# A change to a kernel

A Trainium2 kernel in Tile for eight cores. Each change is traced through the code before it is run; then its result is given, and at the end why.

## The inputs

From the reference program:

~~~python
D_MODEL = 1024
BATCH = 1
SEQ = 1024
DEPTH = 1
MIX_WIDTH = D_MODEL
ATT_WIDTH = MIX_WIDTH // 2
GMLP_WIDTH = MIX_WIDTH - ATT_WIDTH
ATT_HEAD_DIM = 64
N_ATT_HEADS = ATT_WIDTH // ATT_HEAD_DIM
N_GMLP_GROUPS = 8
GMLP_GROUP_DIM = GMLP_WIDTH // N_GMLP_GROUPS
CHUNK = 128
Q_BLOCK = 128
D_FF = 2816
CONV_WIDTH = 3
EPS = 1e-6
Q_END = ATT_WIDTH
K_END = 2 * ATT_WIDTH
V_END = 3 * ATT_WIDTH
U_END = V_END + GMLP_WIDTH
G_END = U_END + GMLP_WIDTH
IN_COLS = G_END + N_ATT_HEADS
kernel_name = "fox_gmlp_convffn_hybrid"
_drawn_inputs = setup_float32
def setup_float32(seed: int = 0) -> dict:
    key = jax.random.key(0)
    ks = jax.random.split(key, 16)
    f32 = jnp.float32
    x = jax.random.normal(ks[0], (BATCH, SEQ, D_MODEL), f32)
    norm_mix_g = 1.0 + 0.02 * jax.random.normal(ks[1], (DEPTH, D_MODEL), f32)
    w_in = jax.random.normal(ks[2], (DEPTH, D_MODEL, IN_COLS), f32) * D_MODEL ** -0.5
    b_forget = 2.0 + 0.5 * jax.random.normal(ks[3], (DEPTH, N_ATT_HEADS), f32)
    gmlp_norm_g = 1.0 + 0.02 * jax.random.normal(ks[4], (DEPTH, GMLP_WIDTH), f32)
    w_spatial = jax.random.normal(ks[5], (DEPTH, N_GMLP_GROUPS, CHUNK, CHUNK), f32) * CHUNK ** -0.5
    b_spatial = 1.0 + 0.1 * jax.random.normal(ks[6], (DEPTH, N_GMLP_GROUPS, CHUNK), f32)
    w_out = jax.random.normal(ks[7], (DEPTH, MIX_WIDTH, D_MODEL), f32) * MIX_WIDTH ** -0.5
    norm_ffn_g = 1.0 + 0.02 * jax.random.normal(ks[8], (DEPTH, D_MODEL), f32)
    w_up = jax.random.normal(ks[9], (DEPTH, D_MODEL, 2 * D_FF), f32) * D_MODEL ** -0.5
    conv_w = jax.random.normal(ks[10], (DEPTH, CONV_WIDTH, 2 * D_FF), f32) * CONV_WIDTH ** -0.5
    conv_b = 0.01 * jax.random.normal(ks[11], (DEPTH, 2 * D_FF), f32)
    w_down = jax.random.normal(ks[12], (DEPTH, D_FF, D_MODEL), f32) * D_FF ** -0.5
    norm_final_g = 1.0 + 0.02 * jax.random.normal(ks[13], (D_MODEL,), f32)
    return {"x": x, "norm_mix_g": norm_mix_g, "w_in": w_in, "b_forget": b_forget,
            "gmlp_norm_g": gmlp_norm_g, "w_spatial": w_spatial, "b_spatial": b_spatial,
            "w_out": w_out, "norm_ffn_g": norm_ffn_g, "w_up": w_up, "conv_w": conv_w,
            "conv_b": conv_b, "w_down": w_down, "norm_final_g": norm_final_g}
def setup_float32(seed=0):
    import zlib
    import numpy as np
    out = dict(_drawn_inputs(seed))
    spreads = {}
    factors = {'norm_mix_g': 3.543,
     'gmlp_norm_g': 8.0,
     'norm_ffn_g': 4.552,
     'conv_b': 22.153,
     'norm_final_g': 7.537}
    for name, (base, spread) in spreads.items():
        noise = np.random.default_rng([zlib.crc32(name.encode()), seed]).standard_normal(out[name].shape)
        drawn = base * np.exp(spread * noise) if base else spread * noise
        out[name] = __import__('jax').numpy.asarray(drawn.astype(out[name].dtype))
    for name, factor in factors.items():
        out[name] = (out[name] * factor).astype(out[name].dtype)
    return out
def setup_inputs():
    return {k: jnp.asarray(v).astype(jnp.bfloat16) for k, v in setup_float32(0).items()}
~~~

## The kernel

This version passes the check below. Parts that the changes do not touch are left out, as marked.

~~~python
import concourse.bass as bass
from concourse import mybir
from concourse.libnrt import PhysicalAddress
from concourse.replica_groups import get_dma_mask_from_physical, logical_to_physical_core_id
from concourse.kernels.custom_comms.mesh import tile_mesh_allgather_device, tile_mesh_alltoall_device
AF = mybir.ActivationFunctionType
ALU = mybir.AluOpType
AX = mybir.AxisListType
BF = mybir.dt.bfloat16
F32 = mybir.dt.float32
G8 = [list(range(8))]
EPS = 1e-6
NEG = -1.0e30
def input_shard_spec():
    eight = ("core_a", "core_b", "hbm")
    return {
        "w_spatial": (None, eight, None, None),
        "b_spatial": (None, eight, None),
        "gmlp_norm_g": (None, eight),
        "b_forget": (None, eight),
    }
def kernel(tc, ins, outs):
# ... lines 23 to 29 left out
    E = mybir.EngineType
    with tc.sbuf_pool(name="sb", bufs=1) as sb, tc.sbuf_pool(name="wk", bufs=2) as wk, tc.psum_pool(
        name="pp", bufs=8
    ) as pp, tc.manual_schedule(engines={E.PE, E.Activation, E.DVE, E.SP}):
        TAGS = {"ps": 4, "nat": 3, "po": 1}
        def ps(dt=F32, shape=(128, 512), tag="ps"):
            return pp.tile(list(shape), dt, tag=tag, name=tag, bufs=TAGS[tag])
        identf = sb.tile([128, 128], F32, name="identf")
        ident = sb.tile([128, 128], BF, name="ident")
        triu = sb.tile([128, 128], F32, name="triu")
        onesf = sb.tile([128, 128], F32, name="onesf")
        onesb = sb.tile([1, 128], BF, name="onesb")
        maskq = sb.tile([128, 128], BF, name="maskq")
        pairs = sb.tile([128, 128], F32, name="pairs")
        quads = sb.tile([128, 128], F32, name="quads")
        epst = sb.tile([128, 1], F32, name="epst")
        mhalf = sb.tile([128, 64], F32, name="mhalf")
        zb = sb.tile([128, 512], BF, name="zb")
        w_in_sb = sb.tile([128, 8, 321], BF, name="w_in_sb", tag="early0")
        w_out_sb = sb.tile([128, 8, 1024], BF, name="w_out_sb")
        w_up_sb = sb.tile([128, 8, 768], BF, name="w_up_sb")
        w_dn_sb = [sb.tile([128, 3, 1024], BF, name=f"wd{r}") for r in range(6)] + [None, None]
        xt = sb.tile([128, 4, 1024], BF, name="xt", tag="early1")
        xrp = sb.tile([128, 512], BF, name="xrp")
        xr = [sb.tile([128, 512], BF, name=f"xr{h}") for h in range(2)]
        rows = sb.tile([8, 128], BF, name="rows")
        rows2 = sb.tile([9, 128], BF, name="rows2")
        prow = sb.tile([1, 1024 + 65], BF, name="prow")
        cw = sb.tile([4, 768], BF, name="cw")
        wsp = sb.tile([128, 128], BF, name="wsp")
        gate = sb.tile([1, 8], BF, name="gate")
        gatef = sb.tile([1, 1], F32, name="gatef")
# ... lines 62 to 78 left out
        def constants():
            nc.gpsimd.affine_select(out=maskq[:], in_=zb[:, 0:128], compare_op=ALU.is_ge, fill=NEG, base=0,
                                    pattern=[[-1, 128]], channel_multiplier=1)
            nc.gpsimd.affine_select(out=triu[:], in_=onesf[:], compare_op=ALU.is_ge, fill=0.0, base=0,
                                    pattern=[[1, 128]], channel_multiplier=-1)
            for m, n in ((pairs, 64), (quads, 32)):
                for a in range(0, 128, n):
                    nc.gpsimd.tensor_copy(m[a:a + n, :].rearrange("p (b f) -> p b f", f=n),
                                          identf[a:a + n, a:a + n].unsqueeze(1).to_broadcast([n, 128 // n, n]))
        def load_xrp():
            for c in range(2):
                nc.sync.dma_start(out=xrp[c * 64:(c + 1) * 64, :],
                                  in_=x[bass.ds(pid * 64 + 512, 64), c * 512:(c + 1) * 512])
        def load_xr(h):
            v = x[bass.ds(pid * 64 + h * 512, 64), :].rearrange("(q p) (c n) -> c p q n", q=2, c=4)
            for c in range(4):
                nc.sync.dma_start(out=xr[h][c * 32:(c + 1) * 32, :].rearrange("p (q n) -> p q n", q=2), in_=v[c])
        w_in_v = w_in.rearrange("(t p) c -> p t c", p=128)
        def load_w_in():
            nc.sync.dma_start(out=w_in_sb[:, :, 320:321], in_=w_in_v[:, :, bass.ds(pid + 2560, 1)])
            for dst, src in ((128, 1536), (192, 2048), (256, 1024), (0, 0), (64, 512)):
                if dst == 192:
                    load_xrp()
                nc.sync.dma_start(out=w_in_sb[:, :, dst:dst + 64], in_=w_in_v[:, :, bass.ds(pid * 64 + src, 64)])
        nc.gpsimd.dma_start(out=prow[:, 0:64], in_=ins["gmlp_norm_g"][:, :])
        nc.gpsimd.dma_start(out=prow[:, 64:65], in_=ins["b_forget"][:, :])
        def late_loads():
            nc.gpsimd.dma_start(out=wsp[:], in_=ins["w_spatial"][0, 0])
            nc.gpsimd.dma_start(out=prow[:, 65:65 + 1024], in_=ins["norm_final_g"][:].unsqueeze(0))
        def load_rows2():
            nc.sync.dma_start(out=rows2[0:8, :], in_=ins["norm_ffn_g"][0].rearrange("(t p) -> t p", p=128))
            nc.sync.dma_start(out=rows2[8:9, :], in_=ins["b_spatial"][0])
        def load_cw():
            for a in range(2):
                nc.sync.dma_start(out=cw[0:3, a * 384:(a + 1) * 384],
                                  in_=ins["conv_w"][0][:, bass.ds(ff0 + a * 2816, 384)])
                nc.sync.dma_start(out=cw[3:4, a * 384:(a + 1) * 384],
                                  in_=ins["conv_b"][0:1, bass.ds(ff0 + a * 2816, 384)])
        def load_w_out(r0, r1):
            for r in range(r0, r1, 4):
                for a in range(2):
                    w_o = w_out[a * 512 + r * 64:a * 512 + r * 64 + 256, :].rearrange("(r p) n -> p r n", p=64)
                    nc.sync.dma_start(out=w_out_sb[a * 64:(a + 1) * 64, r:r + 4], in_=w_o)
        def load_w_up(a):
            w_up_v = w_up.rearrange("(t p) c -> p t c", p=128)
            nc.sync.dma_start(out=w_up_sb[:, :, a * 384:(a + 1) * 384],
                              in_=w_up_v[:, :, bass.ds(ff0 + a * 2816, 384)])
        def load_w_dn(r0, r1):
            for r in range(r0, r1):
                if r >= 6:
                    w_dn_sb[r] = sb.tile([128, 3, 1024], BF, name=f"wd{r}", tag=f"early{r - 6}")
                if r < 7:
                    nc.sync.dma_start(out=w_dn_sb[r][:, 0:2, :],
                                      in_=w_down[r * 384:r * 384 + 256, :].rearrange("(t p) n -> p t n", p=128))
                    nc.sync.dma_start(out=w_dn_sb[r][:, 2, :], in_=w_down[r * 384 + 256:r * 384 + 384, :])
                else:
                    nc.sync.dma_start(out=w_dn_sb[r][:, 2, :], in_=w_down[2688:2816, :])
        def hold(i, ap):
            nc.sync.dma_start(out=gate[:, i:i + 1], in_=ap)
        par = sb.tile([128, 17], F32, name="par")
        bc65 = sb.tile([128, 65], F32, name="bc65")
        wsT = sb.tile([128, 128], BF, name="wsT")
        def params0():
            p0 = ps()
            nc.tensor.matmul(p0[:, 0:8], lhsT=rows[:], rhs=ident[0:8, 0:8], start=True, stop=True)
            nc.vector.tensor_copy(par[:, 0:8], p0[:, 0:8])
        def params1():
            p1 = ps()
            nc.tensor.matmul(p1[:, 0:65], lhsT=onesb[:], rhs=prow[:, 0:65], start=True, stop=True)
            nc.tensor.matmul(p1[:, 65:74], lhsT=rows2[:], rhs=ident[0:9, 0:9], start=True, stop=True)
            nc.vector.tensor_copy(par[:, 8:17], p1[:, 65:74])
            nc.vector.tensor_scalar(bc65[:, 0:64], p1[:, 0:64], 8.0, None, ALU.mult)
            nc.vector.tensor_copy(bc65[:, 64:65], p1[:, 64:65])
            p2 = ps(BF, (128, 1024))
            nc.tensor.transpose(p2[:, 0:128], wsp[:], ident[:])
            nc.vector.tensor_tensor(wsT[:], p2[:, 0:128], triu[:], ALU.mult)
        qa = sb.tile([66, 1024], BF, name="qa")
        ka = sb.tile([66, 1024], BF, name="ka")
        vaug = sb.tile([128, 8, 65], BF, name="vaug")
        uv = sb.tile([128, 8, 128], BF, name="uv")
        z = sb.tile([128, 8], F32, name="z")
        nlf = sb.tile([128, 8], F32, name="nlf")
        pref = sb.tile([128, 9], F32, name="pref")
        chl = sb.tile([128, 8, 2], BF, name="chl")
        mixN = [sb.tile([128, 4, 128], BF, name=f"mixN{h}") for h in range(2)]
        mixT = [sb.tile([128, 512], BF, name=f"mixT{h}") for h in range(2)]
        mixr = [sb.tile([128, 8, 64], BF, name=f"mixr{h}") for h in range(2)]
        h2 = [sb.tile([128, 512], F32, name=f"h2_{h}") for h in range(2)]
        hs0 = sb.tile([128, 512], BF, name="hs0")
        hs = [sb.tile([128, 512], BF, name=f"hsend{h}") for h in range(2)]
        xT = [sb.tile([128, 8, 512], BF, name=f"xT{h}", tag=f"xT{h}") for h in range(2)]
        rsr = [sb.tile([128, 8, 64], F32, name=f"rsr{h}") for h in range(2)]
        hr = [sb.tile([128, 8, 512], BF, name=f"hrecv{h}") for h in range(2)]
        hc = sb.tile([128, 6, 2 + 1024], BF, name="hc")
        acts = [sb.tile([128, 3, 512], BF, name=f"acts{h}") for h in range(2)]
        actr = [sb.tile([128, 8, 3, 64], BF, name=f"actr{h}") for h in range(2)]
        osend = [sb.tile([128, 2, 256], BF, name=f"os{h}") for h in range(2)]
        gfinq = sb.tile([128, 256], BF, name="gfinq")
        cwT = sb.tile([128, 6, 4], F32, name="cwT")
        def fills():
            nc.vector.memset(pref[:, 0:1], 0.0)
            nc.gpsimd.memset(qa[64:66, :], 1.0)
            nc.gpsimd.memset(vaug[:, :, 64:65], 1.0)
            nc.gpsimd.memset(hc[:, :, 0:2], 0.0)
        def rstd(dst, ms):
            nc.scalar.activation(dst, ms, AF.Ln, bias=epst[:])
            nc.scalar.activation(dst, dst, AF.Exp, scale=-0.5)
        def rstd_pool(dst, ms, dim=1):
            nc.vector.tensor_scalar(dst, ms, EPS * dim, None, ALU.add)
            nc.gpsimd.tensor_tensor(dst, dst, mhalf[:, 0:dst.shape[-1]], ALU.pow)
        def mean_sq(src, s1):
            junk = wk.tile([128, 512], BF, name="junk2", tag="junk2")
            nc.scalar.activation(junk[:, 0:src.shape[-1]], src, AF.Square, scale=1.0 / 32, accum_out=s1)
        def row_rstd(s1, pr, act=True):
            p = ps(tag="nat")
            nc.tensor.matmul(p[:, 0:1], lhsT=pr[:], rhs=s1[:], start=True, stop=True)
            s3 = wk.tile([128, 1], F32, name="s3", tag="s3")
            if act:
                rstd(s3[:], p[:, 0:1])
            else:
                rstd_pool(s3[:], p[:, 0:1])
            return s3
        nts = {}
        def nt_hn(key, src, s3):
            nts[key] = wk.tile([128, 512], BF, name="hn", tag="hn")
            nc.vector.tensor_scalar(nts[key][:], src, s3[:], None, ALU.mult)
        def nt_tr(key):
            tp = ps(BF, (128, 4, 2, 64), "nat")
            for d in range(4):
                nc.tensor.transpose(tp[:, d], nts[key][:, d * 128:(d + 1) * 128], ident[:])
            nts[key] = tp
        def nt_ev(key, gain, dst):
            nc.vector.tensor_tensor(dst.rearrange("p (c d f) -> p d c f", c=2, d=4), nts[key][:],
                                    gain.rearrange("p (c d) -> p d c", c=2).unsqueeze(3).to_broadcast(
                                        [128, 4, 2, 64]), ALU.mult)
        def gather(dst, src):
            tile_mesh_allgather_device(tc, dst, src, "R p f -> S p R f", replica_groups=G8)
        xs = {}
        def x_sq(t):
            junk = wk.tile([128, 1024], BF, name="junk4", tag="ptT", bufs=3)
            s1 = wk.tile([128, 1], F32, name="s1x", tag="s1x", bufs=4)
            s3 = wk.tile([128, 1], F32, name="s3x", tag="s3x", bufs=4)
            nc.scalar.activation(junk[:], xt[:, t, :], AF.Square, scale=1.0 / 32, accum_out=s1[:])
            if t == 1:
                rstd_pool(s3[:], s1[:])
            else:
                rstd(s3[:], s1[:])
            xs[t] = s3
        def x_hn(t):
            hn = wk.tile([128, 1024], BF, name="hn4", tag="pt", bufs=3)
            nc.vector.tensor_scalar(hn[:], xt[:, t, :], xs[t][:], None, ALU.mult)
            xs[t] = hn
        def x_tr(t):
            tp = ps(BF, (128, 8, 128))
            for k in range(8):
                nc.tensor.transpose(tp[:, k], xs[t][:, k * 128:(k + 1) * 128], ident[:])
            xs[t] = tp
        def x_ev(t):
            nc.vector.tensor_tensor(xT[0][:, :, t * 128:(t + 1) * 128], xs[t][:],
                                    par[:, 0:8].unsqueeze(2).to_broadcast([128, 8, 128]), ALU.mult)
        def stage0_send(h):
            nt_ev("x", par[:, 0:8], hs0[:])
            tile_mesh_allgather_device(tc, xT[h][:].rearrange("p k (r f) -> p k r f", r=8),
                                       hs0[:].rearrange("p (k f) -> p k f", k=8), "R p k f -> S p k R f",
                                       replica_groups=G8)
        def warm(n, src, tag="ps"):
            p = ps(tag=tag)
            for i in range(n):
                nc.tensor.matmul(p[:], lhsT=zb[:, 0:128], rhs=src, start=(i == 0), stop=(i == n - 1))
        pns = {}
        def nat(h, t, k0=0, k1=8):
            if t % 2 == 0 and k0 == 0:
                pns[h, t // 2] = ps(F32, (128, 2, 193), "nat")
            pn = pns[h, t // 2]
            for kt in range(k0, k1):
                nc.tensor.matmul(pn[:, t % 2, :], lhsT=xT[h][:, kt, t * 128:(t + 1) * 128],
                                 rhs=w_in_sb[:, kt, 128:321], start=(kt == 0), stop=(kt == 7))
        def zadd(h, tt):
            T = 4 * h + 2 * tt
            nc.vector.tensor_scalar(z[:, T:T + 2], pns[h, tt][:, :, 192], bc65[:, 64:65], None, ALU.add)
        def vcopy(h, tts=range(2)):
            for tt in tts:
                T = 4 * h + 2 * tt
                nc.vector.tensor_copy(vaug[:, T:T + 2, 0:64], pns[h, tt][:, :, 128:192])
        def gelu(h, tt):
            T = 4 * h + 2 * tt
            nc.scalar.activation(uv[:, T:T + 2, :], pns[h, tt][:, :, 0:128], AF.Gelu_apprx_tanh)
        def qk(h, k0, k1):
            if k0 == 0:
                pns[h, "q"] = ps()
            for kt in range(k0, k1):
                nc.tensor.matmul(pns[h, "q"][:], lhsT=w_in_sb[:, kt, 0:128], rhs=xT[h][:, kt, :],
                                 start=(kt == 0), stop=(kt == 7))
        def qk_out(h, i):
            cols = slice(h * 512, h * 512 + 512)
            pq = pns[h, "q"]
            if i == 0:
                nc.scalar.mul(qa[0:64, cols], pq[0:64, :], 0.125)
            else:
                nc.scalar.copy(ka[0:64, cols], pq[64:128, :])
        def forget1(h):
            t4 = slice(4 * h, 4 * h + 4)
            ab = wk.tile([128, 4], F32, name="ab", tag="ab")
            ex = wk.tile([128, 4], F32, name="ex", tag="ex")
            ln = wk.tile([128, 4], F32, name="ln", tag="ln")
            mn = wk.tile([128, 4], F32, name="mn", tag="mn")
            nc.vector.tensor_scalar(mn[:], z[:, t4], 0.0, None, ALU.min)
            nc.vector.scalar_tensor_tensor(ab[:], mn[:], 2.0, z[:, t4], ALU.mult, ALU.subtract)
            nc.scalar.activation(ex[:], ab[:], AF.Exp)
            nc.scalar.activation(ln[:], ex[:], AF.Ln, bias=1.0)
            pns[h, "f"] = (ln, mn)
        def forget2(h):
            t4 = slice(4 * h, 4 * h + 4)
            ln, mn = pns[h, "f"]
            nc.vector.tensor_tensor(nlf[:, t4], ln[:], mn[:], ALU.subtract)
            nc.vector.tensor_tensor_scan(pref[:, 4 * h + 1:4 * h + 5], onesf[:, 0:4], nlf[:, t4],
                                         pref[:, 4 * h:4 * h + 1], ALU.mult, ALU.add)
        def forget3(h):
            t4 = slice(4 * h, 4 * h + 4)
            pc = ps()
            nc.tensor.matmul(pc[:, 0:4], lhsT=triu[:], rhs=nlf[:, t4], start=True, stop=False)
            nc.tensor.matmul(pc[:, 0:4], lhsT=onesf[:], rhs=pref[:, t4], start=False, stop=True)
            nc.vector.tensor_copy(chl[:, t4, 0], pc[:, 0:4])
            nc.vector.tensor_tensor(chl[:, t4, 1], pc[:, 0:4], chl[:, t4, 0], ALU.subtract)
        def crow_mm(h):
            pr = ps()
            for t in range(4):
                nc.tensor.matmul(pr[64:66, t * 128:(t + 1) * 128], lhsT=chl[:, 4 * h + t, :], rhs=ident[:],
                                 start=True, stop=True)
            pns[h, "c"] = pr
        def crow_out(h):
            nc.vector.tensor_copy(ka[64:66, h * 512:h * 512 + 512], pns[h, "c"][64:66, :])
        vns = [None, None]
        def gmlp1a_v(h):
            t4 = slice(4 * h, 4 * h + 4)
            sq = wk.tile([128, 4, 64], F32, name="sq", tag="sq")
            nc.gpsimd.tensor_tensor(sq[:], uv[:, t4, 64:128], uv[:, t4, 64:128], ALU.mult)
            sg_ss = wk.tile([128, 4], F32, name="sg_ss", tag="sg_ss")
            nc.vector.reduce_sum(sg_ss[:], sq[:], axis=AX.X)
            pns[h, "ss"] = sg_ss
            vg = wk.tile([128, 4, 64], F32, name="vg", tag="vg")
            nc.gpsimd.tensor_tensor(vg[:], uv[:, t4, 64:128], bc65[:, 0:64].unsqueeze(1).to_broadcast([128, 4, 64]),
                                    ALU.mult)
            pns[h, "vg"] = vg
        def gmlp1a_s(h):
            rs = wk.tile([128, 4], F32, name="sg_rs", tag="sg_rs")
            rstd_pool(rs[:], pns[h, "ss"][:], 64)
            pns[h, "rs"] = rs
        def gmlp1b(h):
            vns[h] = wk.tile([128, 4, 64], BF, name="vn", tag="vn")
            nc.gpsimd.tensor_tensor(vns[h][:], pns[h, "vg"][:],
                                    pns[h, "rs"][:].unsqueeze(2).to_broadcast([128, 4, 64]), ALU.mult)
        def gmlp2(h):
            t4 = slice(4 * h, 4 * h + 4)
            pm = ps(F32, (128, 4, 64), "nat")
            nc.tensor.matmul(pm[:], lhsT=wsT[:], rhs=vns[h][:], start=True, stop=True)
            nc.vector.scalar_tensor_tensor(mixN[h][:, :, 64:128], pm[:], par[:, 16:17], uv[:, t4, 0:64], ALU.add,
                                           ALU.mult)
        pts, ptTs, pos = {}, {}, [None, None]
        def att_s(h, i):
            T = 4 * h + i
            parts = []
            for c in range(h + 1):
                w = 512 if c < h else (i + 1) * 128
                p = ps()
                nc.tensor.matmul(p[:, 0:w], lhsT=qa[:, T * 128:T * 128 + 128], rhs=ka[:, c * 512:c * 512 + w],
                                 start=True, stop=(c < h))
                if c == h:
                    nc.tensor.matmul(p[:, w - 128:w], lhsT=ident[:], rhs=maskq[:], start=False, stop=True)
                parts.append((p, c, w))
            pts[h, i] = parts
        def att_m(h, i, part=None):
            if part in (None, 0):
                pts[h, i, "m"] = wk.tile([128, 2], F32, name="mx", tag="mx", bufs=4)
            mx = pts[h, i, "m"]
            for p, c, w in pts[h, i]:
                if part in (None, c):
                    nc.vector.reduce_max(mx[:, c:c + 1], p[:, 0:w], axis=AX.X, negate=True)
            if h and part in (None, 1):
                nc.vector.tensor_tensor(mx[:, 0:1], mx[:, 0:1], mx[:, 1:2], ALU.min)
        def att_e(h, i):
            pt = wk.tile([128, 1024], BF, name="pt", tag="pt", bufs=3)
            for p, c, w in pts[h, i]:
                nc.scalar.activation(pt[:, c * 512:c * 512 + w], p[:, 0:w], AF.Exp, bias=pts[h, i, "m"][:, 0:1])
            pts[h, i] = pt
        def att_t(h, i):
            n = 4 * h + i + 1
            tp = ps(BF, (128, 1024), "nat" if h else "ps")
            for j in range(n):
                nc.tensor.transpose(tp[:, j * 128:(j + 1) * 128], pts[h, i][:, j * 128:(j + 1) * 128], ident[:])
            pts[h, i] = tp
        def att_c(h, i):
            n = 4 * h + i + 1
            pT = wk.tile([128, 1024], BF, name="ptT", tag="ptT", bufs=3)
            if h and i < 1:
                nc.scalar.copy(pT[:, 0:n * 128], pts[h, i][:, 0:n * 128])
            else:
                nc.vector.tensor_copy(pT[:, 0:n * 128], pts[h, i][:, 0:n * 128])
            ptTs[h, i] = pT
        def att_v(h, i):
            n = 4 * h + i + 1
            if i == 0:
                pos[h] = ps(F32, (128, 4, 65), "po")
            if h and i == 3:
                pos[h] = pos[h], ps(F32, (128, 4, 65), "nat")
            p = pos[h][1] if h and i == 3 else pos[h]
            for j in range(n):
                nc.tensor.matmul(p[:, i, :], lhsT=ptTs[h, i][:, j * 128:(j + 1) * 128], rhs=vaug[:, j, :],
                                 start=(j == 0), stop=(j == n - 1))
        def finish_att(h, t0=0, t1=4):
            p = pos[h] if not isinstance(pos[h], tuple) else pos[h][1 if t0 == 3 else 0]
            rec = wk.tile([128, 4], F32, name="rec", tag="rec")
            nc.vector.reciprocal(rec[:, t0:t1], p[:, t0:t1, 64])
            nc.vector.tensor_tensor(mixN[h][:, t0:t1, 0:64], p[:, t0:t1, 0:64],
                                    rec[:, t0:t1].unsqueeze(2).to_broadcast([128, t1 - t0, 64]), ALU.mult)
        def finish_mix(h, t0=0, t1=4):
            tp = ps(BF, (128, 4, 128))
            for t in range(t0, t1):
                nc.tensor.transpose(tp[:, t, :], mixN[h][:, t, :], ident[:])
            nc.vector.tensor_copy(mixT[h][:].rearrange("p (a b) -> p a b", a=4)[:, t0:t1], tp[:, t0:t1])
        def exchange1(h):
            tile_mesh_alltoall_device(tc, mixr[h][:], mixT[h][:].rearrange("p (s f) -> p s f", s=8),
                                      "R p S f -> S p R f", replica_groups=G8)
        sent = {}
        hns = {}
        s1s, s3s = [None, None], [None, None]
        def stage3_p(h, q):
            return s1s[h][q][:, 0:256] if h else s1s[h][0][:, q * 256:(q + 1) * 256]
        def stage3_x(h):
            s1s[h] = [ps() for _ in range(1 + h)]
            for i, p in enumerate(s1s[h]):
                n = 512 // (1 + h)
                nc.tensor.matmul(p[:, 0:n], lhsT=ident[:], rhs=xr[h][:, i * n:(i + 1) * n], start=True, stop=False)
        def stage3_mm(h, q, r0=0, r1=8):
            for r in range(r0, r1):
                for c in range(4):
                    nc.tensor.matmul(stage3_p(h, q)[c * 32:(c + 1) * 32, :],
                                     lhsT=mixr[h][:, r, q * 32:(q + 1) * 32],
                                     rhs=w_out_sb[:, r, c * 256:(c + 1) * 256], start=False,
                                     stop=(r == 7 and (h == 1 or q == 1)), tile_position=(0, c * 32))
        def stage3_hn(h, q=None):
            if q is None:
                hns[h] = wk.tile([128, 512], BF, name="hn", tag="hn")
                nc.vector.tensor_copy(hns[h][:], s1s[h][0][:])
            else:
                if q == 0:
                    hns[h] = wk.tile([128, 512], BF, name="hn", tag="hn")
                nc.vector.tensor_copy(hns[h][:, q * 256:(q + 1) * 256], stage3_p(h, q))
        def stage3_sq(h):
            s3s[h] = wk.tile([128, 2], F32, name="s12", tag="s12")
            for q in range(2):
                mean_sq(hns[h][:, q * 256:(q + 1) * 256], s3s[h][:, q:q + 1])
        def stage3_h2(h):
            n = 512 // (1 + h)
            for i, p in enumerate(s1s[h]):
                nc.scalar.copy(h2[h][:, i * n:(i + 1) * n], p[:, 0:n])
        def stage3_tr(h, q):
            tp = ps(BF, (128, 2, 4, 32), "nat")
            for j in range(2):
                nc.tensor.transpose(tp[:, j], hns[h][:, q * 256 + j * 128:q * 256 + j * 128 + 128], ident[:])
            nts[h, q] = tp
        def stage3_ev(h, q):
            g = par[:, 8:16].rearrange("p (c j) -> p j c", c=4).unsqueeze(3).to_broadcast([128, 2, 4, 32])
            nc.vector.tensor_tensor(hs[h][:, q * 256:(q + 1) * 256].rearrange("p (j c r) -> p j c r", j=2, c=4),
                                    nts[h, q][:], g, ALU.mult)
        def stage3_rs(h):
            p = ps(tag="nat")
            if h == 0:
                sp = wk.tile([128, 2, 32], F32, name="sp", tag="sp")
                nc.vector.tensor_tensor(sp[:], quads[:, 0:32].unsqueeze(1).to_broadcast([128, 2, 32]),
                                        s3s[h][:].unsqueeze(2).to_broadcast([128, 2, 32]), ALU.mult)
                nc.tensor.matmul(p[:, 0:64], lhsT=onesf[:], rhs=sp[:], start=True, stop=True)
                rsb = p
            else:
                nc.tensor.matmul(p[:, 0:2], lhsT=quads[:], rhs=s3s[h][:], start=True, stop=True)
                rsb = wk.tile([128, 2], F32, name="s32", tag="s32")
                rstd_pool(rsb[:], p[:, 0:2])
            s3s[h] = rsb
        def stage3_rs1(h):
            rsb = wk.tile([128, 64], F32, name="rsb", tag="rsb")
            rstd(rsb[:], s3s[h][:, 0:64])
            s3s[h] = rsb
        def stage3_rs2(h):
            sp = wk.tile([128, 2, 32], F32, name="sp", tag="sp")
            nc.vector.tensor_tensor(sp[0:32], quads[0:32, 0:32].unsqueeze(1).to_broadcast([32, 2, 32]),
                                    s3s[h][0:32].unsqueeze(2).to_broadcast([32, 2, 32]), ALU.mult)
            p = ps(tag="nat")
            nc.tensor.matmul(p[:, 0:64], lhsT=onesf[0:32, :], rhs=sp[0:32], start=True, stop=True)
            rsb = wk.tile([128, 64], F32, name="rsb", tag="rsb")
            nc.vector.tensor_copy(rsb[:], p[:, 0:64])
            s3s[h] = rsb
        def stage3_send(cc, h):
            sent[h] = cc.remote_dma_broadcast_einops(hr[h][:], hs[h][:], remote_sem=cc.sems[0],
                                                             repeat="R p f -> S p R f")
        def stage3_send2(cc, h):
            i1 = cc.remote_dma_broadcast_einops(rsr[h][:], s3s[h][:], remote_sem=cc.sems[1],
                                                repeat="R p f -> S p R f")
            cc.wait_inc(cc.sems[0], sent[h], acquire=[hr[h][:]])
            cc.wait_inc(cc.sems[1], i1, acquire=[rsr[h][:]])
        def conv_params():
            pw = ps()
            for ct in range(6):
                nc.tensor.matmul(pw[:, ct * 4:ct * 4 + 4], lhsT=cw[:, ct * 128:ct * 128 + 128], rhs=ident[0:4, 0:4],
                                 start=True, stop=True)
            nc.vector.tensor_copy(cwT[:].rearrange("p a b -> p (a b)"), pw[:, 0:24])
        def gain_params():
            pg = ps()
            for c in range(4):
                nc.tensor.matmul(pg[c * 32:(c + 1) * 32, 0:256], lhsT=onesb[:, 0:32],
                                 rhs=prow[:, 65 + c * 256:65 + (c + 1) * 256], start=True, stop=True)
            nc.scalar.copy(gfinq[:], pg[:, 0:256])
        ys = {}
        ups = {}
        def up_mm(h, ft, a, k0=0, k1=8):
            c0 = a * 384 + ft * 128
            if k0 == 0:
                ups[h, ft, a] = ps()
            for kt in range(k0, k1):
                nc.tensor.matmul(ups[h, ft, a][:], lhsT=w_up_sb[:, kt, c0:c0 + 128],
                                 rhs=hr[h][:].rearrange("p R (q j c r) -> p c j R q r", q=2, j=2, c=4)[:, kt // 2, kt % 2],
                                 start=(kt == 0), stop=(kt == 7))
        def up_hc(h, ft, a):
            b = 2 + h * 512
            nc.vector.tensor_tensor(hc[:, a * 3 + ft, b:b + 512], ups[h, ft, a][:],
                                    rsr[h][:].rearrange("p r f -> p (r f)"), ALU.mult)
        def up_y0(h, ft, a):
            b = 2 + h * 512
            ct = a * 3 + ft
            y0 = wk.tile([128, 512], BF, name="y0", tag="y0")
            y1 = wk.tile([128, 512], BF, name="y1", tag="y1")
            nc.scalar.activation(y0[:], hc[:, ct, b:b + 512], AF.Identity, scale=cwT[:, ct, 2:3],
                                 bias=cwT[:, ct, 3:4])
            nc.scalar.mul(y1[:], hc[:, ct, b - 1:b + 511], cwT[:, ct, 1:2])
            ys[h, ft, a] = y0, y1
        def up_y12(h, ft, a):
            b = 2 + h * 512
            ct = a * 3 + ft
            y0, y1 = ys[h, ft, a]
            y2 = wk.tile([128, 512], BF, name="y2", tag="y2")
            nc.vector.tensor_scalar(y2[:], hc[:, ct, b - 2:b + 510], cwT[:, ct, 0:1], None, ALU.mult)
            nc.vector.tensor_tensor(y0[:], y0[:], y1[:], ALU.add)
            nc.vector.tensor_tensor(y2[:], y2[:], y0[:], ALU.add)
            ys[h, ft, a] = y2
        early = [(a, k) for a in (1, 0) for k in range(8)]
        def fill(n):
            for a, k in early[:n]:
                up_mm(0, 0, a, k, k + 1)
            del early[:n]
        def up_a(h, ft, a):
            up_mm(h, ft, a)
            up_hc(h, ft, a)
            up_y0(h, ft, a)
        def glu_s(h, ft):
            sl = wk.tile([128, 512], BF, name="sl", tag="sl")
            nc.scalar.activation(sl[:], ys[h, ft, 1][:], AF.Silu)
            ys[h, ft, 1] = sl
        def glu_m(h, ft):
            nc.vector.tensor_tensor(acts[h][:, ft, :], ys[h, ft, 1][:], ys[h, ft, 0][:], ALU.mult)
        def exchange3(h):
            tile_mesh_alltoall_device(tc, actr[h][:], acts[h][:].rearrange("p t (s f) -> p t s f", s=8),
                                      "R p t S f -> S p R t f", replica_groups=G8)
        fin = {}
        def stage5(key, rs=range(8), ts=(0, 1, 2)):
            h, q = key
            if key not in fin:
                fin[key] = ps()
            p = fin[key]
            for r in rs:
                for t in ts:
                    if r == 7 and t < 2:
                        continue
                    for c in range(4):
                        nc.tensor.matmul(p[c * 32:(c + 1) * 32, 0:256], lhsT=actr[h][:, r, t, q * 32:q * 32 + 32],
                                         rhs=w_dn_sb[r][:, t, c * 256:(c + 1) * 256], start=(r == 0 and t == 0),
                                         stop=(r == 7 and t == 2), tile_position=(0, c * 32))
        def stage5_sq(key):
            h, q = key
            h3 = wk.tile([128, 256], F32, name="h3", tag="pt", bufs=3)
            s1 = wk.tile([128, 1], F32, name="s1", tag="s1")
            nc.vector.tensor_tensor(h3[:], fin[key][:, 0:256], h2[h][:, q * 256:(q + 1) * 256], ALU.add)
            mean_sq(h3[:], s1[:])
            fin[key] = (h3, s1)
        def stage5_out(key):
            h, q = key
            h3, s1 = fin[key]
            s3 = row_rstd(s1, quads, h == 1)
            nc.vector.scalar_tensor_tensor(osend[h][:, q, :], h3[:], s3[:], gfinq[:], ALU.mult, ALU.mult)
        arrive = [xT[h][:].rearrange("p r (q n) -> q p r n", q=2) for h in range(2)]
        def send_root(cc, keys):
# ... lines 568 to 579 left out
        def store(key):
            h, q = key
            o = out[h * 512:(h + 1) * 512, :].rearrange("(r q p) (c n) -> q c p r n", q=2, p=32, c=4)[q]
            for c in range(4):
                nc.sync.dma_start(
                    out=o[c], in_=arrive[h][q][c * 32:(c + 1) * 32])
        warm(8, zb[:])
        x_sq(0)
        x_hn(0)
        params0()
        x_tr(0)
        warm(3, zb[:])
        x_sq(1)
        constants()
        late_loads()
        fills()
        load_w_in()
        load_rows2()
        x_sq(2)
        x_ev(0)
        x_hn(1)
        x_tr(1)
        warm(1, zb[:])
        x_sq(3)
        x_hn(2)
        x_tr(2)
        x_ev(1)
        warm(2, zb[:])
        xr1s = wk.tile([128, 1], F32, name="s1", tag="s1")
        mean_sq(xrp[:], xr1s[:])
        x_hn(3)
        x_ev(2)
        nat(0, 0)
        x_tr(3)
        xr1s = row_rstd(xr1s, pairs)
        nc.scalar.preload_act_table_set("gelu_apprx_tanh_and_others")
        nat(0, 1)
        x_ev(3)
        nt_hn("x", xrp[:], xr1s)
        params1()
        nat(0, 2)
        nat(0, 3)
        nt_tr("x")
        gelu(0, 0)
        gelu(0, 1)
        nc.scalar.preload_act_table_set("natural_log_exp_and_others")
        zadd(0, 0)
        zadd(0, 1)
        forget1(0)
        stage0_send(1)
        load_cw()
        load_w_out(0, 4)
        load_xr(0)
        load_xr(1)
        hold(0, hs0[0:1, 0:1])
        load_w_out(4, 8)
        load_w_up(1)
        qk(0, 0, 6)
        forget2(0)
        forget3(0)
        vcopy(0)
        qk(0, 6, 8)
        crow_mm(0)
        qk_out(0, 0)
        qk_out(0, 1)
        crow_out(0)
        conv_params()
        warm(1, zb[:])
        att_s(0, 0)
        att_s(0, 1)
        att_m(0, 0)
        att_e(0, 0)
        att_s(0, 2)
        att_m(0, 1)
        att_e(0, 1)
        att_s(0, 3)
        nat(1, 0)
        att_m(0, 2)
        att_e(0, 2)
        att_m(0, 3)
        att_e(0, 3)
        nat(1, 1)
        gmlp1a_v(0)
        gmlp1a_s(0)
        gmlp1b(0)
        att_t(0, 0)
        att_c(0, 0)
        att_t(0, 1)
        att_c(0, 1)
        nat(1, 2, 0, 4)
        att_v(0, 0)
        att_t(0, 2)
        att_c(0, 2)
        nat(1, 2, 4, 8)
        att_v(0, 1)
        att_t(0, 3)
        att_c(0, 3)
        zadd(1, 0)
        att_v(0, 2)
        nat(1, 3, 0, 4)
        att_v(0, 3)
        gmlp2(0)
        nat(1, 3, 4, 8)
        finish_att(0)
        zadd(1, 1)
        forget1(1)
        qk(1, 0, 2)
        finish_mix(0)
        exchange1(0)
        hold(2, mixT[0][0:1, 0:1])
        hold(1, mixT[0][0:1, 0:1])
        load_w_up(0)
        load_w_dn(0, 1)
        qk(1, 2, 6)
        forget2(1)
        forget3(1)
        nc.scalar.preload_act_table_set("gelu_apprx_tanh_and_others")
        qk(1, 6, 8)
        stage3_x(0)
        stage3_mm(0, 0, 0, 2)
        crow_mm(1)
        qk_out(1, 0)
        qk_out(1, 1)
        crow_out(1)
        gelu(1, 0)
        gelu(1, 1)
        nc.scalar.preload_act_table_set("natural_log_exp_and_others")
        stage3_mm(0, 0, 2, 8)
        stage3_mm(0, 1)
        with tc.collective(replica_groups=G8, shared_outs=[hr[0][:], rsr[0][:]], sems=2) as cc:
            vcopy(1)
            att_s(1, 0)
            stage3_hn(0)
            warm(1, zb[:], "po")
            stage3_tr(0, 0)
            stage3_tr(0, 1)
            att_s(1, 1)
            warm(4, zb[:], "po")
            att_m(1, 0, 0)
            stage3_h2(0)
            stage3_sq(0)
            stage3_ev(0, 0)
            stage3_ev(0, 1)
            stage3_send(cc, 0)
            att_m(1, 0, 1)
            att_e(1, 0)
            att_m(1, 1)
            att_s(1, 2)
            stage3_rs(0)
            att_e(1, 1)
            stage3_rs1(0)
            stage3_send2(cc, 0)
        att_m(1, 2)
        gmlp1a_v(1)
        gmlp1a_s(1)
        gmlp1b(1)
        att_t(1, 0)
        warm(2, zb[:], "po")
        att_c(1, 0)
        att_s(1, 3)
        warm(1, zb[:], "po")
        att_e(1, 2)
        att_m(1, 3)
        att_t(1, 1)
        att_c(1, 1)
        att_e(1, 3)
        nc.scalar.preload_act_table_set("silu_and_others")
        att_v(1, 0)
        att_t(1, 2)
        fill(2)
        att_c(1, 2)
        gmlp2(1)
        att_v(1, 1)
        fill(1)
        att_t(1, 3)
        att_v(1, 2)
        att_c(1, 3)
        finish_att(1, 0, 3)
        fill(4)
        att_v(1, 3)
        finish_mix(1, 0, 3)
        finish_att(1, 3, 4)
# ... lines 762 to 824 left out
            def act_send(i, t0, t1):
                return cc.remote_dma_broadcast_einops(
                    actr[1][:, :, t0:t1, :], acts[1][:, t0:t1, :].rearrange("p t (s f) -> p t s f", s=8),
                    remote_sem=cc.sems[i], rearrange="R p t S f -> S p R t f")
# ... lines 829 to 877 left out
~~~

## The check

Each version is built for the chip and then run in the instruction-level simulator with its race detector on. The run must end, and the outputs must be finite and agree with the reference within bounds. A version can fail by a data race, a semaphore race, a deadlock, NaN or inf, wrong values, a read of memory that it has not written, or a refusal by the build. The simulator fills memory that was never written with NaN and refuses most reads of bytes that still belong to an earlier tile. Tile gives a tile its slot at its first write; tiles of one tag take their slots in the order in which the code first writes them, while other ready work may be reordered; a deadlock over slots is found when the kernel is built.

## Change 1, to the kernel above

~~~diff
--- before.py
+++ after.py
@@ -137,7 +137,8 @@
             nc.sync.dma_start(out=gate[:, i:i + 1], in_=ap)
         par = sb.tile([128, 17], F32, name="par")
         bc65 = sb.tile([128, 65], F32, name="bc65")
-        wsT = sb.tile([128, 128], BF, name="wsT")
+        wsT = sb.tile([128, 2, 128], BF, name="wsT")
+        bsp = sb.tile([128, 2], F32, name="bsp")
         def params0():
             p0 = ps()
             nc.tensor.matmul(p0[:, 0:8], lhsT=rows[:], rhs=ident[0:8, 0:8], start=True, stop=True)
@@ -145,13 +146,18 @@
         def params1():
             p1 = ps()
             nc.tensor.matmul(p1[:, 0:65], lhsT=onesb[:], rhs=prow[:, 0:65], start=True, stop=True)
+            nc.vector.tensor_scalar(bc65[:, 0:64], p1[:, 0:64], 8.0, None, ALU.mult)
+            nc.vector.tensor_copy(bc65[:, 64:65], p1[:, 64:65])
+        def params2():
+            p1 = ps()
             nc.tensor.matmul(p1[:, 65:74], lhsT=rows2[:], rhs=ident[0:9, 0:9], start=True, stop=True)
             nc.vector.tensor_copy(par[:, 8:17], p1[:, 65:74])
-            nc.vector.tensor_scalar(bc65[:, 0:64], p1[:, 0:64], 8.0, None, ALU.mult)
-            nc.vector.tensor_copy(bc65[:, 64:65], p1[:, 64:65])
             p2 = ps(BF, (128, 1024))
             nc.tensor.transpose(p2[:, 0:128], wsp[:], ident[:])
-            nc.vector.tensor_tensor(wsT[:], p2[:, 0:128], triu[:], ALU.mult)
+            nc.vector.tensor_tensor(wsT[:, 1], p2[:, 0:128], triu[:], ALU.mult)
+            nc.vector.tensor_scalar(wsT[:, 0], wsT[:, 1], 0.5, None, ALU.mult)
+            nc.vector.tensor_scalar(bsp[:, 0:1], par[:, 16:17], 0.5, None, ALU.mult)
+            nc.vector.tensor_copy(bsp[:, 1:2], par[:, 16:17])
         qa = sb.tile([66, 1024], BF, name="qa")
         ka = sb.tile([66, 1024], BF, name="ka")
         vaug = sb.tile([128, 8, 65], BF, name="vaug")
@@ -225,7 +231,7 @@
                 rstd(s3[:], s1[:])
             xs[t] = s3
         def x_hn(t):
-            hn = wk.tile([128, 1024], BF, name="hn4", tag="pt", bufs=3)
+            hn = wk.tile([128, 1024], BF, name="hn4", tag="pt", bufs=4)
             nc.vector.tensor_scalar(hn[:], xt[:, t, :], xs[t][:], None, ALU.mult)
             xs[t] = hn
         def x_tr(t):
@@ -260,6 +266,21 @@
             for tt in tts:
                 T = 4 * h + 2 * tt
                 nc.vector.tensor_copy(vaug[:, T:T + 2, 0:64], pns[h, tt][:, :, 128:192])
+        def gelu_s(h, tt):
+            px = pns[h, tt][:, :, 0:128]
+            g = wk.tile([128, 2, 128], F32, name="ge", tag="y0")
+            nc.scalar.activation(g[:], px, AF.Square, scale=0.044715 ** 0.5)
+            pns[h, tt, "g"] = g
+        def gelu_i(h, tt):
+            g = pns[h, tt, "g"]
+            nc.vector.scalar_tensor_tensor(g[:], g[:], 1.0, pns[h, tt][:, :, 0:128], ALU.add, ALU.mult)
+        def gelu_t(h, tt):
+            g = pns[h, tt, "g"]
+            nc.scalar.activation(g[:], g[:], AF.Tanh, scale=0.7978845608028654)
+        def gelu_d(h, tt):
+            T = 4 * h + 2 * tt
+            nc.vector.scalar_tensor_tensor(uv[:, T:T + 2, :], pns[h, tt, "g"][:], 1.0, pns[h, tt][:, :, 0:128],
+                                           ALU.add, ALU.mult)
         def gelu(h, tt):
             T = 4 * h + 2 * tt
             nc.scalar.activation(uv[:, T:T + 2, :], pns[h, tt][:, :, 0:128], AF.Gelu_apprx_tanh)
@@ -311,18 +332,18 @@
         vns = [None, None]
         def gmlp1a_v(h):
             t4 = slice(4 * h, 4 * h + 4)
-            sq = wk.tile([128, 4, 64], F32, name="sq", tag="sq")
+            sq = wk.tile([128, 4, 64], F32, name="sq", tag="sl")
             nc.gpsimd.tensor_tensor(sq[:], uv[:, t4, 64:128], uv[:, t4, 64:128], ALU.mult)
             sg_ss = wk.tile([128, 4], F32, name="sg_ss", tag="sg_ss")
             nc.vector.reduce_sum(sg_ss[:], sq[:], axis=AX.X)
             pns[h, "ss"] = sg_ss
-            vg = wk.tile([128, 4, 64], F32, name="vg", tag="vg")
+            vg = wk.tile([128, 4, 64], F32, name="vg", tag="y1")
             nc.gpsimd.tensor_tensor(vg[:], uv[:, t4, 64:128], bc65[:, 0:64].unsqueeze(1).to_broadcast([128, 4, 64]),
                                     ALU.mult)
             pns[h, "vg"] = vg
         def gmlp1a_s(h):
             rs = wk.tile([128, 4], F32, name="sg_rs", tag="sg_rs")
-            rstd_pool(rs[:], pns[h, "ss"][:], 64)
+            rstd_pool(rs[:], pns[h, "ss"][:], 64 if h else 256)
             pns[h, "rs"] = rs
         def gmlp1b(h):
             vns[h] = wk.tile([128, 4, 64], BF, name="vn", tag="vn")
@@ -331,8 +352,8 @@
         def gmlp2(h):
             t4 = slice(4 * h, 4 * h + 4)
             pm = ps(F32, (128, 4, 64), "nat")
-            nc.tensor.matmul(pm[:], lhsT=wsT[:], rhs=vns[h][:], start=True, stop=True)
-            nc.vector.scalar_tensor_tensor(mixN[h][:, :, 64:128], pm[:], par[:, 16:17], uv[:, t4, 0:64], ALU.add,
+            nc.tensor.matmul(pm[:], lhsT=wsT[:, h], rhs=vns[h][:], start=True, stop=True)
+            nc.vector.scalar_tensor_tensor(mixN[h][:, :, 64:128], pm[:], bsp[:, h:h + 1], uv[:, t4, 0:64], ALU.add,
                                            ALU.mult)
         pts, ptTs, pos = {}, {}, [None, None]
         def att_s(h, i):
@@ -357,7 +378,7 @@
             if h and part in (None, 1):
                 nc.vector.tensor_tensor(mx[:, 0:1], mx[:, 0:1], mx[:, 1:2], ALU.min)
         def att_e(h, i):
-            pt = wk.tile([128, 1024], BF, name="pt", tag="pt", bufs=3)
+            pt = wk.tile([128, 1024], BF, name="pt", tag="pt", bufs=4)
             for p, c, w in pts[h, i]:
                 nc.scalar.activation(pt[:, c * 512:c * 512 + w], p[:, 0:w], AF.Exp, bias=pts[h, i, "m"][:, 0:1])
             pts[h, i] = pt
@@ -377,7 +398,7 @@
             ptTs[h, i] = pT
         def att_v(h, i):
             n = 4 * h + i + 1
-            if i == 0:
+            if pos[h] is None:
                 pos[h] = ps(F32, (128, 4, 65), "po")
             if h and i == 3:
                 pos[h] = pos[h], ps(F32, (128, 4, 65), "nat")
@@ -553,7 +574,7 @@
                                          stop=(r == 7 and t == 2), tile_position=(0, c * 32))
         def stage5_sq(key):
             h, q = key
-            h3 = wk.tile([128, 256], F32, name="h3", tag="pt", bufs=3)
+            h3 = wk.tile([128, 256], F32, name="h3", tag="pt", bufs=4)
             s1 = wk.tile([128, 1], F32, name="s1", tag="s1")
             nc.vector.tensor_tensor(h3[:], fin[key][:, 0:256], h2[h][:, q * 256:(q + 1) * 256], ALU.add)
             mean_sq(h3[:], s1[:])
@@ -588,6 +609,7 @@
         x_hn(0)
         params0()
         x_tr(0)
+        params1()
         warm(3, zb[:])
         x_sq(1)
         constants()
@@ -611,21 +633,19 @@
         x_ev(2)
         nat(0, 0)
         x_tr(3)
+        nat(0, 1)
         xr1s = row_rstd(xr1s, pairs)
-        nc.scalar.preload_act_table_set("gelu_apprx_tanh_and_others")
-        nat(0, 1)
         x_ev(3)
         nt_hn("x", xrp[:], xr1s)
-        params1()
         nat(0, 2)
+        zadd(0, 0)
+        gelu_s(0, 0)
         nat(0, 3)
         nt_tr("x")
-        gelu(0, 0)
-        gelu(0, 1)
-        nc.scalar.preload_act_table_set("natural_log_exp_and_others")
-        zadd(0, 0)
         zadd(0, 1)
+        gelu_s(0, 1)
         forget1(0)
+        nc.scalar.preload_act_table_set("exp_and_others")
         stage0_send(1)
         load_cw()
         load_w_out(0, 4)
@@ -636,61 +656,68 @@
         load_w_up(1)
         qk(0, 0, 6)
         forget2(0)
+        gelu_i(0, 0)
+        gelu_i(0, 1)
         forget3(0)
-        vcopy(0)
         qk(0, 6, 8)
         crow_mm(0)
         qk_out(0, 0)
         qk_out(0, 1)
+        gelu_t(0, 0)
+        gelu_t(0, 1)
         crow_out(0)
-        conv_params()
-        warm(1, zb[:])
+        params2()
+        gelu_d(0, 0)
+        warm(2, zb[:], "po")
+        att_s(0, 3)
+        att_s(0, 2)
+        att_s(0, 1)
+        att_m(0, 3)
+        att_e(0, 3)
+        gelu_d(0, 1)
         att_s(0, 0)
-        att_s(0, 1)
+        att_m(0, 2)
+        att_e(0, 2)
+        nat(1, 0)
+        att_m(0, 1)
+        att_e(0, 1)
+        att_t(0, 3)
+        att_c(0, 3)
         att_m(0, 0)
         att_e(0, 0)
-        att_s(0, 2)
-        att_m(0, 1)
-        att_e(0, 1)
-        att_s(0, 3)
-        nat(1, 0)
-        att_m(0, 2)
-        att_e(0, 2)
-        att_m(0, 3)
-        att_e(0, 3)
-        nat(1, 1)
+        nc.scalar.preload_act_table_set("natural_log_exp_and_others")
         gmlp1a_v(0)
         gmlp1a_s(0)
+        vcopy(0)
         gmlp1b(0)
+        nat(1, 1, 0, 4)
+        att_t(0, 2)
+        att_c(0, 2)
+        att_v(0, 3)
+        nat(1, 1, 4, 8)
+        att_t(0, 1)
+        att_c(0, 1)
+        att_v(0, 2)
         att_t(0, 0)
         att_c(0, 0)
-        att_t(0, 1)
-        att_c(0, 1)
-        nat(1, 2, 0, 4)
+        att_v(0, 1)
+        nat(1, 2, 0, 2)
+        zadd(1, 0)
         att_v(0, 0)
-        att_t(0, 2)
-        att_c(0, 2)
-        nat(1, 2, 4, 8)
-        att_v(0, 1)
-        att_t(0, 3)
-        att_c(0, 3)
-        zadd(1, 0)
-        att_v(0, 2)
-        nat(1, 3, 0, 4)
-        att_v(0, 3)
         gmlp2(0)
-        nat(1, 3, 4, 8)
         finish_att(0)
-        zadd(1, 1)
-        forget1(1)
-        qk(1, 0, 2)
+        nat(1, 2, 2, 8)
         finish_mix(0)
         exchange1(0)
         hold(2, mixT[0][0:1, 0:1])
         hold(1, mixT[0][0:1, 0:1])
         load_w_up(0)
         load_w_dn(0, 1)
-        qk(1, 2, 6)
+        conv_params()
+        nat(1, 3)
+        zadd(1, 1)
+        forget1(1)
+        qk(1, 0, 6)
         forget2(1)
         forget3(1)
         nc.scalar.preload_act_table_set("gelu_apprx_tanh_and_others")
~~~

### Trace

1. The diff, hunk by hunk.
- `wsT` becomes [128,2,128]; new `bsp` is [128,2] F32.
- `params1` keeps the `prow` part. New `params2` takes rows2/`wsp`, fills `wsT[:,1]`, `wsT[:,0]` and `bsp`, and takes two `ps` tiles.
- Tag `pt` goes from 3 to 4 buffers in `x_hn`, `att_e` and `stage5_sq`.
- New `gelu_s/_i/_t/_d`, with an F32 tile `ge` in tag `y0`.
- `sq` moves to tag `sl` and `vg` to `y1`; the eps factor is 256 for h=0.
- `gmlp2` uses `wsT[:, h]` and `bsp[:, h:h+1]`.
- `att_v` allocates on `pos[h] is None`.
- `params1()` moves after `x_tr(0)`.
- First-half order changes: zadd and gelu pieces, `exp_and_others` preload, late `params2`, attention rows 3,2,1,0, late `vcopy(0)`, split `nat(1,1)`/`nat(1,2)`, later `conv_params`, `nat(1,3)` and `forget1(1)`.

2. Does the early `params1` read unwritten bytes? It reads `onesb` and `prow[:,0:65]`. Both `prow` DMAs into 0:64 and 64:65 are traced before the main sequence, so the read follows them as a dependency. `onesb` is not written in `constants`, `fills` or any printed function; its writer can only be in the omitted setup lines, which precede every function. `late_loads` writes 65:1089, which is disjoint. `bc65` columns 0:65 are complete before `zadd(0,0)`.

3. `params2` reads `rows2` (`load_rows2`), `wsp` (`late_loads`) and `triu` (`constants`), all issued earlier. It writes a fresh `p1`, only columns 65:74, and copies exactly those. `par[:,8:17]` now comes later; its readers are `bsp` in the same function and `stage3_ev`, much later. `x_ev` and `stage0_send` read only `par[:,0:8]`, from `params0`.

4. Arithmetic of the new gelu. Square with scale sqrt(0.044715) gives 0.044715x². `gelu_i` gives (g+1)x = x+0.044715x³. Tanh with 0.79788 follows, and `gelu_d` gives (t+1)x, which is twice gelu. Is the doubling cancelled? For v, the sum of squares is 4S; with `EPS*256` the root argument is 4(S+64·EPS), so the factor is halved, `vg` is doubled, and `vn` is unchanged. For u, doubled u meets `wsT[:,0]` = 0.5W and `bsp[:,0]` = 0.5b, so (0.5Wv+0.5b)·2u is the old value. For h=1, `gelu(1,·)` is plain, with `wsT[:,1]`, `bsp[:,1]` and 64. The indices match. `vcopy` takes columns 128:192 from PSUM, untouched by the doubling.

5. Operand legality. `gelu_i` and `gelu_d` each have one SBUF and one PSUM input; the Trainium skill's PSUM page allows VectorE one PSUM tensor input. `gelu_i` writes `g` in place at equal positions. ScalarE reads PSUM and writes F32 SBUF. Square already runs in this phase. Tanh sits with exp in `exp_and_others`, as the Trainium skill's ScalarE page states, and the following `att_e` calls need only Exp. `natural_log_exp_and_others` is back before `forget1(1)`'s Ln.

6. Wk slots. `ge` is 2·128·4 = 1024 B, equal to `y0`; two tiles in two slots, both released by `gelu_d`. `sq` and `vg` are 1024 B, equal to `sl` and `y1`; the halves' tiles are read out by `reduce_sum` and `gmlp1b` before `up_y0`/`glu_s` tiles are needed. Space: two dropped tags save 4096 B, the fourth `pt` buffer costs 2048 B, `wsT` 256 B and `bsp` a little: a net fall.

7. `nat` has 3 slots. First-half tiles: `pns[0,0]`, the `row_rstd` tile (released by `rstd`), `pns[0,1]`, then `nt_tr`'s tile in the freed slot. Now `pns[0,0]` and `pns[0,1]` stay live until `vcopy(0)`. Can `nat(1,0)` start? `nt_ev` in `stage0_send` frees the third slot, so yes; `nat(1,1)` shares that tile. `nat(1,2,0,2)` needs a fourth: `vcopy(0)` must have run.
DVE before `vcopy(0)`: `att_m` 3,2,1,0, `gelu_d(0,1)`, `att_c(0,3)`, `gmlp1a` pieces. These need att_s on PE, `gelu_t(0,1)` on ScalarE, `att_t(0,3)`, and Pool's `sq` from `uv`. All the PE work among them precedes `nat(1,2)`, and `sq` needs only `gelu_d`. No cycle. `gmlp2(0)` then takes the slot of `pns[0,1]`, released likewise.

8. `ps` has 4 slots. q, pc, pr and params2's p1 fill four; p2 needs one of these freed, and pc's is free after the `chl` ops, for which `crow_mm`, ahead of p2 on PE, waits. The four `att_s` tiles take slots as they come free: after the `chl` ops, `qk_out`, `crow_out`, the `par` copy and `wsT[:,1]`, less the one that p2 took. The releases on DVE precede `att_m(0,3)`, and `qk_out` precedes `att_e(0,3)` on ScalarE, so none waits on a later PE instruction. `att_t(0,3)` takes the score tile that `att_e(0,3)` freed. The early phase (warm, p0, `x_tr(0)`, p1) has `warm(3)` reuse the first warm's slot.

9. `pt`, `ptT`, `mx`, `po`. Four `att_e` tiles fit four `pt` slots; four `mx` fit four. `ptT` has 3: `att_c(0,0)` needs `att_v(0,3)` done, which PE runs before `att_t(0,0)`. `po`: the warm tile is finished before `att_v(0,3)`, which now creates `pos[0]`; i=2,1,0 find it. For h=1, i=0 still creates it and i=3 splits the tuple. Each column group closes before the next `start`, so clearing the bank's bits destroys no open sum. `finish_att(0)` follows all four.

10. Does `vaug` arrive in time? `vcopy(0)` precedes `att_c(0,2)` on DVE, and `att_v(0,3)` depends on it through tracked data. `nat(1,1)` is cut at 4 and `nat(1,2)` at 2, each covering 0..7; interleaved matmuls land in other banks. `zadd(1,0)` comes after both parts of `pns[1,0]`. `qk(1,0,6)` plus `(6,8)` is complete. `conv_params` still runs before any `up_y0`, and `cw` is loaded ahead of the holds on SP.

11. Could ScalarE's `gelu_s` and DVE's `zadd` collide on one bank? They share `pns[0,tt]`, one Tile tensor, and Tile serializes two engines on a bank of one tensor. The later `gelu_d` and `vcopy` are both DVE.

12. The omitted setup, `send_root` and the tail are unseen; the early `params1` depends on `onesb`'s writer there. The riskiest new access is `nat(1,2,0,2)` taking a slot held longer by the late `vcopy(0)`; the DVE position of `vcopy(0)`, ahead of any wait on that matmul, closes it. The doubled gelu is closed by `wsT[:,0]`, `bsp[:,0]` and 256. The forecast is a pass.

Verdict before the run: it passes the check (chance of passing: 86 in 100).

### Result

The version passed the check.

## Why change 1 passed

A near version read memory that it had not written, or went out of bounds:

~~~text
concourse.bass_interp.WorkerFailure: Worker process crashed during simulation: 1 (exit code 1), 2 (exit code 1), 3 (exit code 1), 4 (exit code 1), 5 (exit code 1), 6 (exit code 1), 7 (exit code 1), 8 (exit code 1)
Worker 1 raised RuntimeError: Attempt to read data for sbuf tensor bc65_157 (id: 38) accessed memory that's uninitialized
(The other workers' errors are in this exception's `raised`, and on stderr.)
~~~

From that version to this one:

~~~diff
--- before.py
+++ after.py
@@ -147,8 +147,10 @@
             p1 = ps()
             nc.tensor.matmul(p1[:, 0:65], lhsT=onesb[:], rhs=prow[:, 0:65], start=True, stop=True)
+            nc.vector.tensor_scalar(bc65[:, 0:64], p1[:, 0:64], 8.0, None, ALU.mult)
+            nc.vector.tensor_copy(bc65[:, 64:65], p1[:, 64:65])
+        def params2():
+            p1 = ps()
             nc.tensor.matmul(p1[:, 65:74], lhsT=rows2[:], rhs=ident[0:9, 0:9], start=True, stop=True)
             nc.vector.tensor_copy(par[:, 8:17], p1[:, 65:74])
-            nc.vector.tensor_scalar(bc65[:, 0:64], p1[:, 0:64], 8.0, None, ALU.mult)
-            nc.vector.tensor_copy(bc65[:, 64:65], p1[:, 64:65])
             p2 = ps(BF, (128, 1024))
             nc.tensor.transpose(p2[:, 0:128], wsp[:], ident[:])
@@ -608,4 +610,5 @@
         params0()
         x_tr(0)
+        params1()
         warm(3, zb[:])
         x_sq(1)
@@ -664,5 +667,5 @@
         gelu_t(0, 1)
         crow_out(0)
-        params1()
+        params2()
         gelu_d(0, 0)
         warm(2, zb[:], "po")
~~~

The change could most easily have broken on `bc65`. `zadd(0, 0)`, now right after `nat(0, 2)`, adds `bc65[:, 64:65]`, and `forget1(0)` consumes the resulting `z`. `params2()` with its late inputs stands only after `crow_out(0)`. The code keeps this right by splitting the old function. `params1()` right after `x_tr(0)` needs only `onesb` and `prow[:, 0:65]`, whose two DMAs are traced earlier, and it fills all 65 columns of `bc65`.

Moving the whole function up instead would have put its reads of `rows2`, `triu` and `wsp` ahead of `load_rows2()`, `constants()` and `late_loads()` (not run).

In the near version one `params1()` held both parts and was called after `crow_out(0)`. The message names `bc65_157` as read uninitialized; the reader is likely `zadd(0, 0)`, the first in code order. The deciding rule is from the code and Tile's access tracking: a read traced ahead of the write gets no wait on that write, which can only be ordered after it.

The doubled gelu also cancels: `wsT[:, 0]` and `bsp[:, 0:1]` carry 0.5, and `64 if h else 256` makes the root argument 4(S + 64·EPS).

On a chip. No chip run of this version is shown, and a pass in the simulator leaves that open.

The trace in hindsight. The forecast was right. Step 2 decided it: it named both `prow` DMAs as earlier, and put `bc65` columns 0:65 "complete before `zadd(0,0)`", which is the very read on which the near version failed.

Step 2 is false in "omitted setup lines, which precede every function": `ps` is defined before the second gap. That `onesb` is written there was a guess on left-out lines; the run settles that it is written in time. Recounted, the rest holds: 4096 B saved against 2048 + 256 B and `bsp`, three `nat` slots, four `ps` slots, three `ptT` slots. The run also settles the slot doubts of steps 6 to 9 for the build, and the values of step 4 in the simulator.

To carry over. When a reordering moves a consumer such as `zadd` ahead, or delays a function that fills several parameters, check for each filled tile that its writer is traced before the first reader, and that the writer's own inputs are loaded before its new place.
